# Weight-chunk matmuls on TensorE reordered into paired 64-row tiles over two PSUM banks

A Trainium2 kernel in raw Bass, reviewed for correctness before it was run.

## The reference

~~~python
import jax, jax.numpy as jnp
from jax import lax
import numpy as np
D_MODEL = 2048
BATCH = 1
SEQ = 256
DEPTH = 2
CHUNK = 64
Q_BLOCK = 128
ROPE_THETA = 10000.0
EPS = 1e-6
NEG_INF = -1e30
N_BRANCH = 4
BRANCH_WIDTH = 512
A_GROUPS = 4
A_GROUP_W = 128
A_WIDTH = A_GROUPS * A_GROUP_W
A_BLOCK = 128
B_HEADS = 4
B_Q_RANK = 512
B_KV_RANK = 256
B_NOPE = 128
B_ROPE = 64
B_V = 128
B_WIDTH = B_HEADS * B_V
C_HEADS = 4
C_HEAD_DIM = 128
C_WIDTH = C_HEADS * C_HEAD_DIM
C_IDX_HEADS = 8
C_IDX_DIM = 64
C_TOPK = 256
D_HEADS = 8
D_KV_HEADS = 2
D_HEAD_DIM = 64
D_WIDTH = D_HEADS * D_HEAD_DIM
D_WINDOW = 128
D_WINDOW_CHUNKS = D_WINDOW // CHUNK
IN_SPLITS = (
    ("a_u", A_WIDTH), ("a_v", A_WIDTH), ("a_z", A_WIDTH),
    ("b_cq", B_Q_RANK), ("b_ckv", B_KV_RANK), ("b_kr", B_ROPE), ("b_z", B_WIDTH),
    ("c_q", C_WIDTH), ("c_k", C_HEAD_DIM), ("c_v", C_HEAD_DIM),
    ("c_iq", C_IDX_HEADS * C_IDX_DIM), ("c_ik", C_IDX_DIM), ("c_iw", C_IDX_HEADS), ("c_z", C_WIDTH),
    ("d_q", D_WIDTH), ("d_k", D_KV_HEADS * D_HEAD_DIM), ("d_v", D_KV_HEADS * D_HEAD_DIM), ("d_z", D_WIDTH),
    ("gate", N_BRANCH * D_MODEL),
)
IN_WIDTH = sum(w for _, w in IN_SPLITS)
kernel_name = "chunk_causal_hybrid_gated_parallel_mixers"
def rmsnorm(x, g):
    x32 = x.astype(jnp.float32)
    y = x32 * lax.rsqrt(jnp.mean(x32 * x32, axis=-1, keepdims=True) + EPS) * g.astype(jnp.float32)
    return y.astype(x.dtype)
def layernorm(x, g):
    x32 = x.astype(jnp.float32)
    mu = jnp.mean(x32, axis=-1, keepdims=True)
    xc = x32 - mu
    y = xc * lax.rsqrt(jnp.mean(xc * xc, axis=-1, keepdims=True) + EPS) * g.astype(jnp.float32)
    return y.astype(x.dtype)
def rope_tables(seq, dim):
    inv = 1.0 / (ROPE_THETA ** (jnp.arange(0, dim, 2, dtype=jnp.float32) / dim))
    ang = jnp.arange(seq, dtype=jnp.float32)[:, None] * inv[None, :]
    return jnp.cos(ang), jnp.sin(ang)
def apply_rope(x, cos, sin):
    x1, x2 = jnp.split(x.astype(jnp.float32), 2, axis=-1)
    c = cos[None, :, None, :]
    s = sin[None, :, None, :]
    return jnp.concatenate([x1 * c - x2 * s, x1 * s + x2 * c], axis=-1).astype(x.dtype)
def split_columns(proj):
    offs = np.cumsum([w for _, w in IN_SPLITS])[:-1].tolist()
    parts = jnp.split(proj, offs, axis=-1)
    return {name: p for (name, _), p in zip(IN_SPLITS, parts)}
def block_chunk_mask(q0, q1, k1):
    tq = jnp.arange(q0, q1) // CHUNK
    tk = jnp.arange(k1) // CHUNK
    return tk[None, :] <= tq[:, None]
def gmlp_branch(u, v, ln_g, w_s, b_s):
    bsz, s_len, _ = u.shape
    u = jax.nn.gelu(u)
    v = layernorm(jax.nn.gelu(v), ln_g)
    nb = s_len // A_BLOCK
    vb = v.reshape(bsz, nb, A_BLOCK, A_GROUPS, A_GROUP_W)
    pos = jnp.arange(A_BLOCK) // CHUNK
    mask = pos[None, :] <= pos[:, None]
    w = jnp.where(mask[None], w_s, 0.0).astype(v.dtype)
    mixed = jnp.einsum('gts,bnsgc->bntgc', w, vb) + b_s.T.astype(v.dtype)[None, None, :, :, None]
    return u * mixed.reshape(bsz, s_len, A_WIDTH)
def chunk_causal_attention(q, k, v, scale):
    s_len = q.shape[1]
    outs = []
    for i in range(s_len // Q_BLOCK):
        q0, q1 = i * Q_BLOCK, (i + 1) * Q_BLOCK
        sc = jnp.einsum('bthd,bshd->bhts', q[:, q0:q1], k[:, :q1]).astype(jnp.float32) * scale
        sc = jnp.where(block_chunk_mask(q0, q1, q1)[None, None], sc, NEG_INF)
        p = jax.nn.softmax(sc, axis=-1).astype(v.dtype)
        outs.append(jnp.einsum('bhts,bshd->bthd', p, v[:, :q1]))
    return jnp.concatenate(outs, axis=1)
def mla_branch(c_q, c_kv, k_r, q_norm_g, kv_norm_g, w_uq, w_ukv, cos, sin):
    bsz, s_len, _ = c_q.shape
    q = jnp.einsum('bsr,rhd->bshd', rmsnorm(c_q, q_norm_g), w_uq)
    q = jnp.concatenate([q[..., :B_NOPE], apply_rope(q[..., B_NOPE:], cos, sin)], axis=-1)
    kv = jnp.einsum('bsr,rhd->bshd', rmsnorm(c_kv, kv_norm_g), w_ukv)
    k_rope = apply_rope(k_r[:, :, None, :], cos, sin)
    k = jnp.concatenate([kv[..., :B_NOPE],
                         jnp.broadcast_to(k_rope, (bsz, s_len, B_HEADS, B_ROPE))], axis=-1)
    o = chunk_causal_attention(q, k, kv[..., B_NOPE:], (B_NOPE + B_ROPE) ** -0.5)
    return o.reshape(bsz, s_len, B_WIDTH)
def dsa_branch(q, k, v, iq, ik, iw, ik_norm_g, cos_h, sin_h, cos_i, sin_i):
    bsz, s_len, _ = q.shape
    q = apply_rope(q.reshape(bsz, s_len, C_HEADS, C_HEAD_DIM), cos_h, sin_h)
    k = apply_rope(k[:, :, None, :], cos_h, sin_h)[:, :, 0]
    iq = apply_rope(iq.reshape(bsz, s_len, C_IDX_HEADS, C_IDX_DIM), cos_i, sin_i)
    ik = apply_rope(layernorm(ik, ik_norm_g)[:, :, None, :], cos_i, sin_i)[:, :, 0]
    iw = iw.astype(jnp.float32) * (C_IDX_HEADS ** -0.5)
    n_sel = min(C_TOPK, s_len // 4)
    gather = jax.vmap(lambda arr, idx: arr[idx])
    outs = []
    for i in range(s_len // Q_BLOCK):
        q0, q1 = i * Q_BLOCK, (i + 1) * Q_BLOCK
        dots = jnp.einsum('bthd,bsd->bths', iq[:, q0:q1], ik[:, :q1]).astype(jnp.float32)
        score = jnp.einsum('bth,bths->bts', iw[:, q0:q1], jax.nn.relu(dots * C_IDX_DIM ** -0.5))
        score = jnp.where(block_chunk_mask(q0, q1, q1)[None], score, NEG_INF)
        _, idx = lax.top_k(score, min(n_sel, q1))
        ks = gather(k, idx)
        vs = gather(v, idx)
        valid = (idx // CHUNK) <= (jnp.arange(q0, q1) // CHUNK)[None, :, None]
        sc = jnp.einsum('bthd,btkd->bhtk', q[:, q0:q1], ks).astype(jnp.float32) * C_HEAD_DIM ** -0.5
        sc = jnp.where(valid[:, None], sc, NEG_INF)
        p = jax.nn.softmax(sc, axis=-1).astype(vs.dtype)
        outs.append(jnp.einsum('bhtk,btkd->bthd', p, vs))
    return jnp.concatenate(outs, axis=1).reshape(bsz, s_len, C_WIDTH)
def swa_sink_branch(q, k, v, sinks, cos, sin):
    bsz, s_len, _ = q.shape
    nc = s_len // CHUNK
    grp = D_HEADS // D_KV_HEADS
    q = apply_rope(q.reshape(bsz, s_len, D_HEADS, D_HEAD_DIM), cos, sin)
    k = apply_rope(k.reshape(bsz, s_len, D_KV_HEADS, D_HEAD_DIM), cos, sin)
    qc = q.reshape(bsz, nc, CHUNK, D_KV_HEADS, grp, D_HEAD_DIM)
    kc = k.reshape(bsz, nc, CHUNK, D_KV_HEADS, D_HEAD_DIM)
    vc = v.reshape(bsz, nc, CHUNK, D_KV_HEADS, D_HEAD_DIM)
    def band(t):
        tp = jnp.concatenate([jnp.zeros_like(t[:, :D_WINDOW_CHUNKS - 1]), t], axis=1)
        return jnp.concatenate([tp[:, j:j + nc] for j in range(D_WINDOW_CHUNKS)], axis=2)
    kb, vb = band(kc), band(vc)
    key_chunk = jnp.arange(nc)[:, None] - (D_WINDOW_CHUNKS - 1) + jnp.arange(D_WINDOW_CHUNKS)[None, :]
    valid = jnp.repeat(key_chunk >= 0, CHUNK, axis=1)
    sc = jnp.einsum('bcqkgd,bcjkd->bckgqj', qc, kb).astype(jnp.float32) * D_HEAD_DIM ** -0.5
    sc = jnp.where(valid[None, :, None, None, None, :], sc, NEG_INF)
    sink = jnp.broadcast_to(sinks.astype(jnp.float32).reshape(D_KV_HEADS, grp)[None, None, :, :, None, None],
                            sc.shape[:-1] + (1,))
    p = jax.nn.softmax(jnp.concatenate([sc, sink], axis=-1), axis=-1)[..., :-1].astype(vb.dtype)
    o = jnp.einsum('bckgqj,bcjkd->bcqkgd', p, vb)
    return o.reshape(bsz, s_len, D_WIDTH)
def hybrid_layer(x, pre_g, w_in, a_ln_g, a_w_s, a_b_s, b_q_norm_g, b_kv_norm_g, b_w_uq, b_w_ukv,
                 c_ik_norm_g, d_sinks, w_branch, w_out, post_g, rope64, rope128):
    bsz, s_len, _ = x.shape
    h = rmsnorm(x, pre_g)
    pr = split_columns(jnp.einsum('bsd,de->bse', h, w_in))
    cos64, sin64 = rope64
    cos128, sin128 = rope128
    ya = gmlp_branch(pr['a_u'], pr['a_v'], a_ln_g, a_w_s, a_b_s) * jax.nn.silu(pr['a_z'])
    yb = mla_branch(pr['b_cq'], pr['b_ckv'], pr['b_kr'], b_q_norm_g, b_kv_norm_g,
                    b_w_uq, b_w_ukv, cos64, sin64) * jax.nn.silu(pr['b_z'])
    yc = dsa_branch(pr['c_q'], pr['c_k'], pr['c_v'], pr['c_iq'], pr['c_ik'], pr['c_iw'], c_ik_norm_g,
                    cos128, sin128, cos64, sin64) * jax.nn.silu(pr['c_z'])
    yd = swa_sink_branch(pr['d_q'], pr['d_k'], pr['d_v'], d_sinks, cos64, sin64) * jax.nn.silu(pr['d_z'])
    gates = jax.nn.sigmoid(pr['gate'].reshape(bsz, s_len, N_BRANCH, D_MODEL))
    merged = None
    for b, yb_ in enumerate((ya, yb, yc, yd)):
        term = gates[:, :, b] * jnp.einsum('bsw,wd->bsd', yb_, w_branch[b])
        merged = term if merged is None else merged + term
    out = rmsnorm(jnp.einsum('bsd,de->bse', merged, w_out), post_g)
    return x + out
def setup_inputs(seed: int = 0) -> dict:
    key = jax.random.key(seed)
    ks = jax.random.split(key, 16)
    f32 = jnp.float32
    def nrm(k, shape, scale):
        return jax.random.normal(k, shape, f32) * scale
    return {
        "x": nrm(ks[0], (BATCH, SEQ, D_MODEL), 1.0),
        "pre_norm_g": 1.0 + nrm(ks[1], (DEPTH, D_MODEL), 0.02),
        "w_in": nrm(ks[2], (DEPTH, D_MODEL, IN_WIDTH), D_MODEL ** -0.5),
        "a_ln_g": 1.0 + nrm(ks[3], (DEPTH, A_WIDTH), 0.02),
        "a_w_s": nrm(ks[4], (DEPTH, A_GROUPS, A_BLOCK, A_BLOCK), A_BLOCK ** -0.5),
        "a_b_s": 1.0 + nrm(ks[5], (DEPTH, A_GROUPS, A_BLOCK), 0.02),
        "b_q_norm_g": 1.0 + nrm(ks[6], (DEPTH, B_Q_RANK), 0.02),
        "b_kv_norm_g": 1.0 + nrm(ks[7], (DEPTH, B_KV_RANK), 0.02),
        "b_w_uq": nrm(ks[8], (DEPTH, B_Q_RANK, B_HEADS, B_NOPE + B_ROPE), B_Q_RANK ** -0.5),
        "b_w_ukv": nrm(ks[9], (DEPTH, B_KV_RANK, B_HEADS, B_NOPE + B_V), B_KV_RANK ** -0.5),
        "c_ik_norm_g": 1.0 + nrm(ks[10], (DEPTH, C_IDX_DIM), 0.02),
        "d_sinks": nrm(ks[11], (DEPTH, D_HEADS), 0.5),
        "w_branch": nrm(ks[12], (DEPTH, N_BRANCH, BRANCH_WIDTH, D_MODEL), BRANCH_WIDTH ** -0.5),
        "w_out": nrm(ks[13], (DEPTH, D_MODEL, D_MODEL), D_MODEL ** -0.5),
        "post_norm_g": 1.0 + nrm(ks[14], (DEPTH, D_MODEL), 0.02),
    }
def reference(x, pre_norm_g, w_in, a_ln_g, a_w_s, a_b_s, b_q_norm_g, b_kv_norm_g, b_w_uq, b_w_ukv,
              c_ik_norm_g, d_sinks, w_branch, w_out, post_norm_g):
    s_len = x.shape[1]
    rope64 = rope_tables(s_len, 64)
    rope128 = rope_tables(s_len, 128)
    for l in range(DEPTH):
        x = hybrid_layer(x, pre_norm_g[l], w_in[l], a_ln_g[l], a_w_s[l], a_b_s[l],
                         b_q_norm_g[l], b_kv_norm_g[l], b_w_uq[l], b_w_ukv[l],
                         c_ik_norm_g[l], d_sinks[l], w_branch[l], w_out[l], post_norm_g[l],
                         rope64, rope128)
    return x
_drawn_inputs = setup_inputs
def setup_inputs(seed=0):
    import zlib
    import numpy as np
    out = dict(_drawn_inputs(seed))
    spreads = {}
    factors = {'a_ln_g': 3.243, 'a_b_s': 2.791, 'b_q_norm_g': 8.0, 'b_kv_norm_g': 6.114, 'd_sinks': 8.0}
    for name, (base, spread) in spreads.items():
        noise = np.random.default_rng([zlib.crc32(name.encode()), seed]).standard_normal(out[name].shape)
        drawn = base * np.exp(spread * noise) if base else spread * noise
        out[name] = __import__('jax').numpy.asarray(drawn.astype(out[name].dtype))
    for name, factor in factors.items():
        out[name] = (out[name] * factor).astype(out[name].dtype)
    return out
~~~

## The kernel before

This version passed the check below.

Parts that the change does not touch are left out, as marked.

~~~python
from contextlib import ExitStack
import numpy as np
import concourse.bass as bass
from concourse import mybir
F32 = mybir.dt.float32
F32R = mybir.dt.float32r
BF16 = mybir.dt.bfloat16
I32 = mybir.dt.int32
ALU = mybir.AluOpType
ACT = mybir.ActivationFunctionType
AX_X = mybir.AxisListType.X
P = 128
DEPTH, SEQ, D_MODEL = 2, 256, 2048
TT = SEQ // P
KT = D_MODEL // P
CHUNK = 64
N_BRANCH, BW = 4, 512
BKT = BW // P
A_GROUPS = 4
B_HEADS, B_NOPE, B_ROPE, B_V = 4, 128, 64, 128
B_Q_RANK, B_KV_RANK = 512, 256
QW = B_NOPE + B_ROPE
KVW = B_NOPE + B_V
C_HEADS, C_DIM = 4, 128
I_HEADS, I_DIM = 8, 64
N_SEL = SEQ // 4
D_HEADS, D_KV, D_DIM = 8, 2, 64
EPS = 1e-6
NEG = -1e30
TAKEN = -3e38
COL = {}
# ... lines 32 to 37 left out
MIX = _at
KC = 2
NW = 512
MG = 12
MW = MIX // MG
SLOTS = 4
CPG = KT // KC
NG = D_MODEL // NW
GATES = N_BRANCH * NG
LATENT_AT = 9
LATENT = 8
CPB = BKT // KC
CG = CPG + CPB
# ... lines 51 to 53 left out
CHUNKS = OUT0 + NG * CPG
assert MW * MG == MIX and CHUNKS % SLOTS == 0 and LATENT0 % SLOTS == 0 and MW % 2 == 0
LAT_GROUPS = 4
DR_GATE = MG + LAT_GROUPS
DR_OUT = DR_GATE + GATES
DRAINS = DR_OUT + NG
PAIRS = 2
GELU_C, GELU_S = 0.044715, float(np.sqrt(2.0 / np.pi))
PE_STEPS = ([f"hT{b}" for b in range(8)] +
# ... lines 63 to 65 left out
ACT_STEPS = (["gains"] + [f"hT{b}" for b in range(8)] +
# ... lines 67 to 69 left out
DVE_STEPS = (["hT0", "hT1", "xn1", "hT2", "hT3", "xn2", "hT4", "hT5", "xn3", "hT6", "hT7", "rn",
# ... lines 71 to 74 left out
POOL_STEPS = ["mask", "gelu", "kr", "q", "c", "d"]
# ... lines 76 to 84 left out
def trunk(nc, x, pre_norm_g, w_in, a_ln_g, a_w_s, a_b_s, b_q_norm_g, b_kv_norm_g, b_w_uq, b_w_ukv,
          c_ik_norm_g, d_sinks, w_branch, w_out, post_norm_g, tables, masks, out):
    with ExitStack() as ctx:
        def sb(name, shape, dt=F32):
            return ctx.enter_context(nc.sbuf_tensor(name, shape, dt))
        def sem(name):
            return ctx.enter_context(nc.semaphore(name))
# ... lines 92 to 127 left out
        ps = ctx.enter_context(nc.psum_tensor("ps", [P, 8, 512], F32))
# ... lines 129 to 148 left out
        g_ln, g_q, g_kv, g_ik, sink = (gains[:, 0:512], gains[:, 512:1024], gains[:, 1024:1280],
                                       gains[:, 1280:1344], gains[:, 1344:1352])
        def part(name, w, t=slice(None)):
            return proj[:, t, COL[name]:COL[name] + w]
        gelu_arg = wide[:, :, 0:2 * BW]
# ... lines 154 to 174 left out
        def c_place(h, t):
            return (4, h * P) if t == 0 else (5 + h // 2, (h % 2) * 2 * P)
        def pair_place(h, t):
            i = h // 2
            return (4 + h % 2, i * P) if t == 0 else (4 + 2 * (h % 2) + i // 2, (i % 2) * 2 * P)
        def by_bank(place, heads, t):
            banks = {}
# ... lines 182 to 184 left out
        def wslot(buf, slot, shape):
            nk, n = shape
            return buf[:, slot].rearrange("p (k n) -> p k n", k=KC)[:, 0:nk, 0:n]
        def w_shape(j):
            if LATENT0 <= j < LATENT0 + LATENT // 2:
# ... lines 190 to 195 left out
        def load_residual(eng, src, n):
            c = slice(n * NW, (n + 1) * NW)
            eng.dma_start(area[:, :, c], src[0].rearrange("(t p) d -> p t d", p=P)[:, :, c]).then_inc(res_loaded[n], 16)
        block = ctx.enter_context(nc.Block())
        @block.sync
        def _(sp):
# ... lines 202 to 205 left out
            def load(l, j, slot, src):
                sp.wait_ge(lo_done, l * CHUNKS + j + 1)
                sp.dma_start(wslot(raw, slot, src.shape[1:]), src).then_inc(raw_loaded[slot], 16)
            def of(w, l, k0, nk, c0, n):
                return w[bass.ds(l, 1), k0 * P:(k0 + nk) * P, bass.ds(c0, n)].rearrange("a (k p) n -> p (a k) n", p=P)
            with nc.sync.Fori(0, DEPTH, 1) as l:
                def mix_groups(g0, n, j0):
# ... lines 213 to 232 left out
                with nc.sync.Fori(0, GATES // 2, 1) as g2:
                    for h in range(2):
                        for c in range(CG):
                            j = GATE0 + h * CG + c + g2 * (2 * CG)
                            if c < CPG:
                                src = of(w_in, l, KC * c, KC, g2 * (2 * NW) + (MIX + h * NW), NW)
                            else:
                                k0 = KC * (c - CPG)
                                src = w_branch[bass.ds(l, 1), bass.ds(g2 // 2, 1), k0 * P:(k0 + KC) * P,
                                               bass.ds((g2 % 2) * (2 * NW) + h * NW, NW)].rearrange(
                                    "a b (k p) n -> p (a b k) n", p=P)
# ... lines 244 to 251 left out
            for i in range(2):
                c = slice(i * NW // 2, (i + 1) * NW // 2)
                sp.wait_ge(head_ready, 2 * DEPTH + i + 1)
                sp.dma_start(out[0].rearrange("(t p) d -> p t d", p=P)[:, :, c], wide[:, :, c]).then_inc(out_stored, 16)
            for n in range(1, NG):
                for t in range(TT):
                    c = slice(n * NW, (n + 1) * NW)
                    sp.wait_ge(out_ready, (n - 1) * TT + t + 1)
                    sp.dma_start(out[0, t * P:(t + 1) * P, c], wide[:, t, c]).then_inc(out_stored, 16)
            sp.wait_ge(out_stored, (2 + (NG - 1) * TT) * 16)
        @block.gpsimd
        def _(pool):
            links = [0]
            POOL_LINKS = 30
# ... lines 266 to 290 left out
            with nc.gpsimd.Fori(0, DEPTH, 1) as l:
# ... lines 292 to 295 left out
                def store(n):
                    c = slice(n * NW, (n + 1) * NW)
                    if n == 0:
                        pool.wait_ge(head_ready, l * 2 + 2)
                    else:
                        pool.wait_ge(dve_s.sem, dve_s.at(l, f"xn{n}"))
                    pool.sem_inc(pool_waited, 1)
# ... lines 303 to 375 left out
        def _(act):
            def split(l, j, jn=None):
                jn = j if jn is None else jn
                n, s = w_shape(jn), jn % SLOTS
                act.wait_ge(raw_loaded[s], (l * CHUNKS + (j - s)) * (16 // SLOTS) + 16)
# ... lines 381 to 385 left out
            def drain(l, q, dst, seen, scale=1.0):
                act.wait_ge(mm_done, l * CHUNKS + seen + 1 + SLOTS)
                act.activation(dst, bank((q % 2) * 2, 0, dst.shape[-1]), ACT.Copy, scale=scale).then_inc(act_drained, 1)
            def turned_hi(l, name, b, dst, scale=1.0, last=True):
                act.wait_ge(pe_s.sem, pe_s.at(l, name))
                ins = act.activation(dst, bank(b), ACT.Copy, scale=scale)
# ... lines 392 to 407 left out
            with nc.scalar.Fori(0, DEPTH, 1) as l:
# ... lines 409 to 428 left out
                def squares(part, c, step):
# ... lines 430 to 432 left out
                    return last
                squares(0, slice(0, 3 * NW), "xn2")
                input_hi(6)
                input_hi(7)
                splits(l, 7, 8)
                squares(1, slice(3 * NW, D_MODEL), "xn3").then_inc(*act_s.did("ss"))
                with nc.scalar.Fori(0, 2, 1) as i:
                    for h in range(2):
# ... lines 441 to 460 left out
                for g in (6, 7, 8):
# ... lines 462 to 465 left out
                    if g == 8:
                        turned_hi(l, "B1", 6, yT[:, 0, 0, 0:2].rearrange("p k s -> p (k s)"), last=False)
                        turned_hi(l, "B1", 7, yT[:, 0, 0, 2:4].rearrange("p k s -> p (k s)"), last=False)
                        turned_hi(l, "B1", 4, yT[:, 1, 0, 0:2].rearrange("p k s -> p (k s)"))
                    splits(l, j + 5, j + 8)
# ... lines 471 to 511 left out
                for G in range(GATES):
# ... lines 513 to 519 left out
                    if G > 0:
                        act.wait_ge(mm_done, l * CHUNKS + (j - 3) + 1 + SLOTS)
                        if G == 1:
                            act.wait_ge(dve_s.sem, dve_s.at(l, "zD"))
                        else:
                            act.wait_ge(dve_drained, l * DRAINS + DR_GATE + G - 1 + PAIRS)
                        for t in range(TT):
# ... lines 527 to 618 left out
        def _(dve):
            links = [0]
            DVE_LINKS = 135
# ... lines 622 to 627 left out
            def split(l, j, jn=None):
                jn = j if jn is None else jn
                n, s = w_shape(jn), jn % SLOTS
                dve.wait_ge(hi_done, l * CHUNKS + j + 1)
# ... lines 632 to 654 left out
            def mean_square(dst, v, n):
                return dve.tensor_tensor_reduce(gate[:, 0, 0:n], v, v, 1.0 / n, EPS,
                                                ALU.mult, ALU.add, dst)
            def turned_lo(l, name, b, dst, hi, scale=1.0, last=True):
                ins = dve.scalar_tensor_tensor(out=dst, in0=bank(b), scalar=scale, in1=hi.bitcast(F32),
                                               op0=ALU.mult, op1=ALU.subtract)
                if last:
# ... lines 662 to 689 left out
            def residual(n, part=0, parts=1, each=None):
                w = NW // parts
                c = slice(n * NW + part * w, n * NW + (part + 1) * w)
                for t in range(TT):
                    last = dve.scalar_tensor_tensor(out=wide[:, t, c], in0=wide[:, t, c], scalar=rs[:, t:t + 1], in1=area[:, t, c],
# ... lines 695 to 709 left out
            with nc.vector.Fori(0, DEPTH, 1) as l:
# ... lines 711 to 820 left out
                dve.wait_ge(act_s.sem, act_s.at(l, "B1"))
                turned_lo(l, "B1", 6, both(yT[:, 0], 1, 0), both(yT[:, 0], 0, 0), last=False)
                turned_lo(l, "B1", 7, both(yT[:, 0], 1, 2), both(yT[:, 0], 0, 2), last=False)
                turned_lo(l, "B1", 4, both(yT[:, 1], 1, 0), both(yT[:, 1], 0, 0))
                splits(l, j + 5, j + 8)
# ... lines 826 to 887 left out
                def index_score(name, t):
                    width = 128 * (t + 1)
                    dve.wait_ge(act_s.sem, act_s.at(l, name))
                    for h in range(I_HEADS):
                        at = ((h % 2) * I_HEADS // 2 + h // 2) * width
                        prev = mask[:, 1, SEQ - width:SEQ] if h == 0 else idx_score[:, t, 0:width]
                        last = dve.scalar_tensor_tensor(out=idx_score[:, t, 0:width], in0=probT[:, at:at + width],
                                                        scalar=iw[:, t, h:h + 1], in1=prev, op0=ALU.mult, op1=ALU.add)
# ... lines 896 to 899 left out
                def select(name, t, r0, r1):
                    width = 128 * (t + 1)
                    first, dst = idx_score[:, t, 0:width], idx_work[:, t, 0:width]
                    for r in range(r0, r1):
                        src = dst if r else first
                        own_wait()
                        link(dve.max(top[:], src))
# ... lines 907 to 910 left out
                        dve.tensor_scalar(sel[:, t, 0:width], dst, NEG, None, ALU.mult).then_inc(*dve_s.did(name))
                def merge(G, ahead=lambda: None):
                    b, n = G // NG, G % NG
                    dve.wait_ge(act_drained, l * DR_OUT + DR_GATE + G + 1 + PAIRS)
                    dve.wait_ge(mm_done, l * CHUNKS + GATE0 + (G + 1) * CG + SLOTS)
                    cols = wide[:, :, n * NW:(n + 1) * NW]
                    for t in range(TT):
                        dst = cols[:, t] if b == 0 else gate[:, t]
                        last = dve.scalar_tensor_tensor(out=dst, in0=gate[:, t], scalar=1.0, in1=bank(2 + t), op0=ALU.add, op1=ALU.mult)
                    if b > 0:
                        link(last)
                        ahead()
                        last = dve.tensor_tensor(cols, cols, gate[:], ALU.add)
                    last.then_inc(dve_drained, 1)
                for G in range(GATES):
                    j = GATE0 + G * CG
                    splits(l, j, j + 1)
                    if G == 3:
                        select("sel1", 1, 0, 3)
                    if G == 0:
                        dve.wait_ge(act_s.sem, act_s.at(l, "B4"))
                        dve.reciprocal(rinv[:, :, 0:4], sums[:, :, 0:4])
                        dve.wait_ge(pe_s.sem, pe_s.at(l, "B5"))
                        dve.tensor_copy(probT[:, 512:1024], bank(5)).then_inc(*dve_s.did("B5"))
                    splits(l, j + 1, j + 4)
                    if G == 0:
                        drain(l, 15, col(11), j - 1, rn_of_tile)
                    else:
                        merge(G - 1)
                    splits(l, j + 4, j + 5)
                    if G == 0:
                        dve.wait_ge(dve_s.sem, dve_s.at(l, "B5"))
                        attended("B6", part("b_cq", BW), part("b_z", BW), 4, B_HEADS, (0, 1))
                    if G == 1:
                        dve.wait_ge(pe_s.sem, pe_s.at(l, "C1"))
                        dve.tensor_copy(cqT[:, 2:4].rearrange("p k s -> p (k s)"), bank(5))
                        dve.tensor_copy(ciqT[:, 2:4].rearrange("p k s -> p (k s)"), bank(7)).then_inc(*dve_s.did("C1"))
                    if G == 2:
                        index_score("C3", 0)
                    if G == 3:
                        select("sel1", 1, 3, 6)
                    if G == 4:
                        maxima("C5", "C5max", c_place, C_HEADS, (0, 1), C_DIM ** -0.5)
                    if G == 5:
                        attended("C7", part("c_q", BW), part("c_z", BW), 4, C_HEADS, (0, 1))
                    if G == 6:
                        dve.wait_ge(pe_s.sem, pe_s.at(l, "D1"))
                        dve.tensor_copy(dqT[:, 2:4].rearrange("p k s -> p (k s)"), bank(5))
                        dve.tensor_copy(dkT.rearrange("p j s -> p (j s)"), bank(6)).then_inc(*dve_s.did("D1"))
                    if G == 7:
                        dve.wait_ge(act_s.sem, act_s.at(l, "D2"))
                        link(dve.tensor_tensor(sums[:, 0], sums[:, 0], ex[:, 0], ALU.add))
                        dve.reciprocal(rinv[:, 0], sums[:, 0])
                        dve.wait_ge(pe_s.sem, pe_s.at(l, "D4"))
                        dve.tensor_copy(probT[:, 512:1024], bank(5)).then_inc(*dve_s.did("D4"))
                    if G == 8:
                        sink_maxima("D3", "D3max", 1)
                    if G == 9:
                        attended("D6b", part("d_q", BW), part("d_z", BW), 4, D_HEADS, (1,))
                    splits(l, j + 5, j + 8)
                    if G == 0:
                        times_silu("zC", "c_z")
                    if G == 2:
                        select("sel0", 0, 0, 8)
                    if G == 3:
                        select("sel1", 1, 6, 8)
                    splits(l, j + 8, j + 10)
                    if G in (0, 5, 9):
                        y_turned({0: "yB", 5: "yC", 9: "yD"}[G], {0: 1, 5: 0, 9: 1}[G], 0.25)
                    if G == 0:
                        times_silu("zD", "d_z")
                    if G == 2:
                        index_score("C4", 1)
                    if G == 4:
                        dve.wait_ge(act_s.sem, act_s.at(l, "C5"))
                        dve.reciprocal(rinv[:, :, 0:4], sums[:, :, 0:4])
                        dve.wait_ge(pe_s.sem, pe_s.at(l, "C6"))
                        dve.tensor_copy(probT[:, 512:1024], bank(5)).then_inc(*dve_s.did("C6"))
                        dve.wait_ge(dve_s.sem, dve_s.at(l, "C6"))
                    if G == 6:
                        sink_maxima("D2", "D2max", 0)
                    if G == 7:
                        dve.wait_ge(dve_s.sem, dve_s.at(l, "D4"))
                        attended("D6a", part("d_q", BW), part("d_z", BW), 6, D_HEADS, (0,))
                    if G == 8:
                        dve.wait_ge(act_s.sem, act_s.at(l, "D3"))
                        link(dve.tensor_tensor(sums[:, 1], sums[:, 1], ex[:, 1], ALU.add))
                        dve.reciprocal(rinv[:, 1], sums[:, 1])
                        dve.wait_ge(pe_s.sem, pe_s.at(l, "D5"))
                        for b in range(2, 4):
                            last = dve.tensor_copy(probT[:, b * 512:(b + 1) * 512], bank(4 + b))
                        last.then_inc(*dve_s.did("D5"))
                        dve.wait_ge(dve_s.sem, dve_s.at(l, "D5"))
                    if G == GATES - 1:
                        dve.wait_ge(act_s.sem, act_s.at(l, "M0"))
                        for i in range(4):
                            turned_lo(l, "M0", 4 + i, both(lhs, 1, 2 * i), both(lhs, 0, 2 * i), last=(i == 3))
                j = OUT0
                splits(l, j, j + 2)
                merge(GATES - 1, lambda: splits(l, j + 2, j + 3))
                dve.wait_ge(act_s.sem, act_s.at(l, "M1"))
                for i in range(2):
                    turned_lo(l, "M1", 4 + i, both(lhs, 1, 8 + 2 * i), both(lhs, 0, 8 + 2 * i), last=(i == 1))
                splits(l, j + 3, j + 5)
                dve.wait_ge(act_s.sem, act_s.at(l, "M2"))
                for i in range(2):
                    turned_lo(l, "M2", 6 + i, both(lhs, 1, 12 + 2 * i), both(lhs, 0, 12 + 2 * i), last=(i == 1))
                splits(l, j + 5, j + 8)
                def out_drain(n):
                    dve.wait_ge(mm_done, l * CHUNKS + OUT0 + (n + 1) * CPG + SLOTS)
                    dve.wait_ge(post_loaded, l * 16 + 16)
                    c, b0 = slice(n * NW, (n + 1) * NW), (n % 2) * 2
                    dve.tensor_tensor(wide[:, 1, c], bank(b0 + 1), post_g[:, c], ALU.mult).then_inc(*dve_s.did(f"og{n}"))
                    dve.wait_ge(act_s.sem, act_s.at(l, f"sq{n}0"))
                    dve.tensor_tensor(wide[:, 0, c], bank(b0), post_g[:, c], ALU.mult).then_inc(dve_drained, 1)
                for n in range(1, NG):
                    j = OUT0 + n * CPG
                    splits(l, j, j + 4)
                    out_drain(n - 1)
                    splits(l, j + 4, j + 8)
                def last_group(t):
                    return dve.tensor_tensor(wide[:, t, 3 * NW:], bank(2 + t), post_g[:, 3 * NW:], ALU.mult)
                dve.wait_ge(act_s.sem, act_s.at(l, "sq30"))
                last_group(0)
                link(dve.tensor_reduce(ms[:, 0:TT], sq[:, :, 0:NG - 1], AX_X, ALU.add))
                link(dve.tensor_scalar(ms[:, 0:TT], ms[:, 0:TT], 1.0 / D_MODEL, EPS, ALU.mult, ALU.add))
                dve.wait_ge(act_s.sem, act_s.at(l, "sq31"))
                link(dve.scalar_tensor_tensor(out=ms[:, 0:TT], in0=sq[:, :, NG - 1], scalar=1.0 / D_MODEL, in1=ms[:, 0:TT],
                                              op0=ALU.mult, op1=ALU.add))
                link(rsqrt(TT))
                stream_head(l * 16 + 32)
                last_group(1).then_inc(dve_drained, 1)
                assert dve_s.n == len(DVE_STEPS)
            assert links[0] == DVE_LINKS, links[0]
            for n in range(1, NG):
                if n == NG - 1:
                    dve.wait_ge(dve_drained, DEPTH * DRAINS + PAIRS)
                dve.wait_ge(res_loaded[n], DEPTH * 16 + 16)
                residual(n, each=out_ready)
        @block.tensor
        def _(pe):
            def chunk(l, j, jn, left, k0, nk, n, b0, first, last):
                s = jn % SLOTS
                pe.wait_ge(lo_done, l * CHUNKS + j + 1 + SLOTS)
                wh, wl = wslot(w_hi, s, (nk, n)), wslot(w_lo, s, (nk, n))
                for k in range(nk):
                    for t in range(TT):
                        hi, lo = (left[:, i, k0 + k, t * P:(t + 1) * P] for i in range(2))
                        o = bank(b0 + t, 0, n)
                        a, z = first and k == 0, last and k == nk - 1
                        pe.matmul(o, hi, wh[:, k], start=a, stop=False)
                        pe.matmul(o, hi, wl[:, k], start=False, stop=False)
                        mm = pe.matmul(o, lo, wh[:, k], start=False, stop=z)
                mm.then_inc(mm_done, 1)
            def chunks(l, j0, left, n, b0, a, b, total=CPG):
                for c in range(a, b):
                    chunk(l, j0 + c, j0 + c, left, KC * c, KC, n, b0, c == 0, c == total - 1)
            def pair_free(l, q):
                pe.wait_ge(act_drained, l * DR_OUT + q + 1 + PAIRS)
                pe.wait_ge(dve_drained, l * DRAINS + q + 1 + PAIRS)
            def turn(b, col, src):
                n = src.shape[-1]
                return pe.transpose(ps[0:n, b, col:col + P], src, ident)
            def turn_y(name, src, b0=4):
                for k in range(BKT):
                    for t in range(TT):
                        last = turn(b0 + k // 2, (k % 2) * SEQ + t * P, src[:, t, k * P:(k + 1) * P])
                last.then_inc(*pe_s.did(name))
            def turn_heads(b0, src, n):
                for k in range(n):
                    for t in range(TT):
                        last = turn(b0 + k // 2, (k % 2) * SEQ + t * P, src[:, t, k * P:(k + 1) * P])
                return last
            def seen(step, name):
                pe.wait_ge(step.sem, step.at(l, name))
            def scores(t, heads, place, m, *parts):
                width = 128 * (t + 1)
                for b, hs in by_bank(place, heads, t):
                    pe.matmul(bank(b, 0, len(hs) * width), identb, m.unsqueeze(1).to_broadcast([P, len(hs), width]),
                              start=True, stop=True)
                for part in parts:
                    mm = products(t, heads, place, part)
                return mm
            def products(t, heads, place, part):
                width = 128 * (t + 1)
                for h in range(heads):
                    b, a = place(h, t)
                    q, k = part(h, t, width)
                    mm = pe.matmul(bank(b, a, width), q, k, start=False, stop=True, skip_group_check=True)
                return mm
            def half(h):
                return slice((h % 2) * 64, (h % 2 + 1) * 64)
            def turn_prob(t, heads, b0, at):
                width = 128 * (t + 1)
                i = 0
                for h in range(heads):
                    for k in range(t + 1):
                        last = turn(b0 + i // 4, (i % 4) * P, prob[:, at + h * width + k * P:at + h * width + (k + 1) * P])
                        i += 1
                return last
            def weigh(t, heads, b, at, d, value):
                for h in range(heads):
                    for k in range(t + 1):
                        i = h * (t + 1) + k
                        mm = pe.matmul(bank(b, h * d, d), probT[:, at + i * P:at + (i + 1) * P], value(k, h),
                                       start=(k == 0), stop=(k == t))
                return mm
            def keep_clock(n):
                for i in range(n):
                    pe.matmul(bank(7), ident, tabs[:], start=True, stop=True)
            pe.wait_ge(consts_loaded, 48)
            pe.transpose(ps[:, 0, 0:40], gain_rows, tabs[0:40, 0:40]).then_inc(gcols_turned, 1)
            pe.wait_ge(gcols_turned, 2)
            with nc.tensor.Fori(0, DEPTH, 1) as l:
                for c in range(CPG):
                    if c in (0, 1, 3, 5):
                        n = (c + 1) // 2
                        for b in (2 * n, 2 * n + 1):
                            if n == 0:
                                pe.wait_ge(head_ready, l * 2 + b + 1)
                            else:
                                seen(dve_s, f"xn{n}")
                            if b >= 4:
                                seen(dve_s, f"hT{b - 4}")
                            for i in range(2):
                                for t in range(TT):
                                    k = 2 * b + i
                                    last = turn(4 + b % 4, i * SEQ + t * P, wide[:, t, k * P:(k + 1) * P])
                            last.then_inc(*pe_s.did(f"hT{b}"))
                        if n == 0:
                            keep_clock(1)
                    seen(dve_s, f"hT{c}")
                    chunk(l, c, c, lhs, KC * c, KC, MW, 0, c == 0, c == CPG - 1)
                with nc.tensor.Fori(0, 2, 1) as i:
                    for h in range(2):
                        if h == 1:
                            pe.wait_ge(act_drained, i * 2 + (l * DR_OUT + 1 + PAIRS))
                            pe.wait_ge(dve_drained, i * 2 + (l * DRAINS + 1 + PAIRS))
                        else:
                            pe.wait_ge(act_drained, i * 2 + (l * DR_OUT + PAIRS))
                            pe.wait_ge(dve_drained, i * 2 + (l * DRAINS + PAIRS))
                        for c in range(CPG):
                            chunk(l, i * (2 * CPG) + ((1 + h) * CPG + c), (1 + h) * CPG + c, lhs, KC * c, KC, MW,
                                  2 * ((1 + h) % 2), c == 0, c == CPG - 1)
                for g in range(5, 9):
                    j = g * CPG
                    b0 = 2 * (g % 2)
                    if g == 5:
                        pe.wait_ge(aw_loaded, l * 32 + 32)
                        for i in range(A_GROUPS):
                            last = turn(4, i * P, a_w[:, i // 2, (i % 2) * P:(i % 2 + 1) * P])
                        last.then_inc(*pe_s.did("A1"))
                    if g == 7:
                        seen(dve_s, "vn")
                        for t in range(TT):
                            for i in range(A_GROUPS):
                                mm = pe.matmul(bank(4 + t, i * P, P), a_wT[:, i], part("a_v", BW, t)[:, i * P:(i + 1) * P],
                                               start=True, stop=True)
                        mm.then_inc(*pe_s.did("A2"))
                    if g == 8:
                        seen(dve_s, "Bn")
                        seen(dve_s, "A2")
                        turn_heads(6, part("b_cq", BW), 4)
                        turn_heads(4, part("b_ckv", B_KV_RANK), 2).then_inc(*pe_s.did("B1"))
                    pair_free(l, g - 2)
                    chunks(l, j, lhs, MW, b0, 0, CPG)
                seen(dve_s, "B1")
                j = LATENT0
                for h in range(2):
                    pair_free(l, 7 + h)
                    n = B_HEADS * QW // 2
                    b0 = 2 * ((9 + h) % 2)
                    for c in range(2):
                        chunk(l, j, j, yT[:, 0], KC * c, KC, n, b0, c == 0, c == 1)
                        j += 1
                for h in range(2):
                    pair_free(l, 9 + h)
                    n = B_HEADS * KVW // 2
                    b0 = 2 * ((11 + h) % 2)
                    for c in range(2):
                        chunk(l, j, j, yT[:, 1], c, 1, n, b0, c == 0, c == 1)
                        j += 1
                for g in range(9, MG):
                    j = LATENT0 + LATENT + (g - 9) * CPG
                    q = g + LAT_GROUPS
                    b0 = 2 * (q % 2)
                    if g == 9:
                        turn_y("yA", part("a_u", BW))
                    if g == 10:
                        seen(act_s, "yA")
                        seen(dve_s, "yA")
                        seen(pool_s, "kr")
                        pair_free(l, 12)
                        kv = lat_kv.rearrange("p t (h w) -> p t h w", h=B_HEADS)
                        for h in range(B_HEADS):
                            for t in range(TT):
                                turn(6 + h // 2, (h % 2) * SEQ + t * P, kv[:, t, h, 0:B_NOPE])
                        for t in range(TT):
                            last = turn(4, t * P, kr_twice[:, t])
                        last.then_inc(*pe_s.did("B3k"))
                    if g == 11:
# ... lines 1212 to 1223 left out
                    if g == 10:
# ... lines 1225 to 1228 left out
                        for h in range(B_HEADS):
                            for t in range(TT):
                                turn(5 + h // 2, (h % 2) * SEQ + t * P, qs[:, t, h, 0:B_NOPE])
                        turn_heads(7, q_rope, 2).then_inc(*pe_s.did("B3q"))
                    if g == 11:
# ... lines 1234 to 1237 left out
                for G in range(GATES):
# ... lines 1239 to 1251 left out
                    if G == 2:
                        seen(act_s, "C2")
                        def index(t):
                            width = 128 * (t + 1)
                            for h in range(I_HEADS):
                                b, a = pair_place(h, t)
                                mm = pe.matmul(bank(b, a, width), ciqT[half(h), h // 2, t * P:(t + 1) * P],
                                               cikT[half(h), 0, 0:width], start=True, stop=True)
                            return mm
                        index(0).then_inc(*pe_s.did("C3"))
                    if G == 4:
# ... lines 1263 to 1291 left out
                    if G == 0:
                        pair_free(l, DR_GATE - 2)
                    else:
                        pe.wait_ge(act_drained, l * DR_OUT + DR_GATE + G + PAIRS)
                    chunks(l, j, lhs, NW, 0, 0, 5)
# ... lines 1297 to 1299 left out
                    if G == 1:
                        seen(act_s, "C1")
                        seen(dve_s, "C1")
                        for t in range(TT):
                            turn(4, t * P, part("c_k", C_DIM, t))
                        for t in range(TT):
                            last = turn(4, SEQ + t * P, ik_twice[:, t])
                        last.then_inc(*pe_s.did("C2"))
                    if G == 2:
# ... lines 1309 to 1340 left out
                    if G == 0:
                        pair_free(l, DR_GATE - 1)
                    else:
                        pe.wait_ge(dve_drained, l * DRAINS + DR_GATE + G + PAIRS)
                    chunks(l, j + CPG, yT[:, b % 2], NW, 2, 0, CPB, CPB)
                seen(dve_s, "M0")
                turn_heads(4, wide[:, :, 2 * NW:3 * NW], 4).then_inc(*pe_s.did("M1"))
                for n in range(NG):
                    if n == 0:
                        pe.wait_ge(act_drained, l * DR_OUT + DR_OUT + PAIRS)
                    elif n == 1:
                        pe.wait_ge(dve_drained, l * DRAINS + DR_OUT + PAIRS)
                    else:
                        seen(act_s, f"sq{n - 2}1")
                        pe.wait_ge(dve_drained, l * DRAINS + DR_OUT + n - 1 + PAIRS)
# ... lines 1356 to 1366 left out
                    elif n < NG - 1:
                        chunks(l, j, lhs, NW, b0, 0, CPG)
                    else:
                        chunks(l, j, lhs, NW, b0, 0, CPG - 1)
                        c = CPG - 1
                        pe.wait_ge(lo_done, (l + 1) * CHUNKS + SLOTS)
                        wh, wl = (wslot(w, (j + c) % SLOTS, (KC, NW)) for w in (w_hi, w_lo))
                        for t in range(TT):
                            for k in range(KC):
                                hi, lo = (lhs[:, i, KC * c + k, t * P:(t + 1) * P] for i in range(2))
                                pe.matmul(bank(b0 + t), hi, wh[:, k], start=False, stop=False)
                                pe.matmul(bank(b0 + t), hi, wl[:, k], start=False, stop=False)
                                mm = pe.matmul(bank(b0 + t), lo, wh[:, k], start=False, stop=k == KC - 1)
                            mm.then_inc(*(pe_s.did("out3") if t == 0 else (mm_done, 1)))
                keep_clock(4)
                assert pe_s.n == len(PE_STEPS)
# ... lines 1383 to 1399 left out
_INS = ["x", "pre_norm_g", "w_in", "a_ln_g", "a_w_s", "a_b_s", "b_q_norm_g", "b_kv_norm_g", "b_w_uq", "b_w_ukv",
        "c_ik_norm_g", "d_sinks", "w_branch", "w_out", "post_norm_g"]
def kernel(**inputs):
    import concourse.bacc as _bacc
    from concourse.bass_utils import run_bass_kernel_spmd as _run
    nc = _bacc.Bacc("TRN2", target_bir_lowering=False, num_devices=1)
    arrays, args = {}, []
    tab, masks = constants()
    for name, a in [(n, np.ascontiguousarray(inputs[n])) for n in _INS] + [("tables", tab), ("masks", masks)]:
        arrays[f"in_{name}_dram"] = a
        args.append(nc.dram_tensor(f"in_{name}_dram", a.shape, mybir.dt.from_np(a.dtype), kind="ExternalInput").ap())
    args.append(nc.dram_tensor("out_0_dram", (1, SEQ, D_MODEL), F32, kind="ExternalOutput").ap())
# ... lines 1412 to 1415 left out
~~~

## The change

The routine that multiplies one streamed weight chunk now cuts the contraction into two 64-row halves of the PE array. The two halves run side by side on different token tiles, hence different PSUM banks, and swap banks in a second turn so that each bank receives both halves. The aim is to let one half load its stationary operand while the other streams. The three split-precision products, the semaphore counts and the drained results stay as they were.

~~~diff
--- before.py
+++ after.py
@@ -1052,16 +1052,18 @@
             def chunk(l, j, jn, left, k0, nk, n, b0, first, last):
                 s = jn % SLOTS
                 pe.wait_ge(lo_done, l * CHUNKS + j + 1 + SLOTS)
                 wh, wl = wslot(w_hi, s, (nk, n)), wslot(w_lo, s, (nk, n))
-                for k in range(nk):
-                    for t in range(TT):
-                        hi, lo = (left[:, i, k0 + k, t * P:(t + 1) * P] for i in range(2))
-                        o = bank(b0 + t, 0, n)
-                        a, z = first and k == 0, last and k == nk - 1
-                        pe.matmul(o, hi, wh[:, k], start=a, stop=False)
-                        pe.matmul(o, hi, wl[:, k], start=False, stop=False)
-                        mm = pe.matmul(o, lo, wh[:, k], start=False, stop=z)
+                for turn in range(2):
+                    for k in range(nk):
+                        for kind in range(3):
+                            for r in (range(2) if turn == 0 else (1, 0)):
+                                t = r if turn == 0 else 1 - r
+                                part = slice(r * 64, (r + 1) * 64)
+                                a = first and turn == 0 and k == 0 and kind == 0
+                                z = last and turn == 1 and k == nk - 1 and kind == 2
+                                mm = pe.matmul(bank(b0 + t, 0, n), left[part, kind // 2, k0 + k, t * P:(t + 1) * P],
+                                               (wl if kind == 1 else wh)[part, k], start=a, stop=z, skip_group_check=True)
                 mm.then_inc(mm_done, 1)
             def chunks(l, j0, left, n, b0, a, b, total=CPG):
                 for c in range(a, b):
                     chunk(l, j0 + c, j0 + c, left, KC * c, KC, n, b0, c == 0, c == total - 1)
~~~

## The check

The check is the build for the chip, then a run in the instruction-level simulator with its race detector on. The run must end, and the outputs must be finite and agree with the reference within bounds. The ways it can end:

A. it passes
B. a data race: two accesses to the same memory (SBUF, PSUM or DRAM) that nothing orders, a PSUM bank conflict among them
C. a semaphore race: a wait that different increments can meet, or an increment or clear that is not ordered with a wait and can change what the wait sees
D. deadlock or hang: instructions wait on each other for ever, whether the build finds the cycle, the simulator stops, or the run times out
E. NaN or inf turns up in an output or on the way
F. wrong values: finite, but they differ from the reference by more than the check allows
G. a read of memory that was never written or still holds another tile's data, or an access out of bounds
H. the build refuses the kernel: no space, an operand or instruction that the hardware rules do not allow, or a check of the builder such as low-precision accumulation
I. the chip stops the program with an error

## The review, before the run

**Coverage.** In turn 0, `t = r`: rows 0–63 feed bank `b0` and rows 64–127 feed `b0+1`. In turn 1, `t = 1 - r`: r=1 feeds `b0` and r=0 feeds `b0+1`. Each bank therefore gets both halves of every `k`.

`kind` 0, 1, 2 gives hi·wh, hi·wl, lo·wh (`kind // 2` is 0, 0, 1), the same three products as before. A chunk with nk=2 issues 24 half-height matmuls in place of 12 full ones. The nk=1 latent chunks work the same way.

**Flags.** `a` holds for turn 0, k=0, kind 0 on both r, so each bank sees exactly one start, on its first write. Output M is 128, so the start clears all four quadrants. `z` falls on the last write of each bank. Later chunks pass `first=False` and accumulate.

**Names and shapes.** `turn` and `part` become locals of `chunk`, so the outer helpers `turn()` and `part()` are untouched, and `chunk` calls neither. Stationary [64,128] and moving [64,n] start at the same partition, 0 or 64.

**Semaphores.** There is still one `mm.then_inc(mm_done, 1)` per chunk, on the last matmul issued (r=0, t=1). The Trainium skill's TensorE page says matmuls complete in program order across row tiles, so this covers the preceding r=1 matmul too. `index(0).then_inc(...)` in the passing version already relies on that. The `lo_done` wait and the release of weight slots are unchanged.

**Bank reuse against ACT and DVE.** Every `pair_free`, `act_drained` or `dve_drained` wait precedes the whole chunk. Touching `b0+1` earlier than before crosses no wait.

**Row-tile bank conflict.** The skill's PSUM page warns that two row tiles writing one bank and quadrant at once collide.
- Inside a turn the halves use different banks.
- At the turn boundary the order is (r0,b0), (r1,b0+1), (r1,b0), (r0,b0+1). The third needs row group 1, so it starts after the second has streamed. The first started earlier with the same N and has finished. The fourth starts after the third, when the second is done.
- At a chunk boundary, (r1,b0), (r0,b0+1) is followed by (r0,b0), (r1,b0+1), and the same argument holds.
- The reversed `(1, 0)` order is what makes this work; with (0,1), r0 could enter `b0+1` just before r1 left it.

This is ordering by FIFO and equal length, with no semaphore. A detector that treats row tiles as unordered could object. Earlier half-row code (`pair_place`) kept the two halves in separate banks within a pass, so it sets no precedent for this handover.

**Builder rules.** Half-row operands at partition 64 already appear in `ciqT[half(h), ...]`. `hi.bitcast(F32)` suggests the chunk operands are F32R, and whether that dtype was already used at half height is not shown. The skill ties float32r to a forced column group, which M=128 satisfies; it states no row restriction.

**Group check.** `chunk` now passes `skip_group_check=True`, but the hand-written last output chunk still issues `pe.matmul(bank(b0 + t), hi, wh[:, k], start=False, stop=False)` without it. If the flag also hides the opening start from the checker, these matmuls would continue a group it never saw. If it only suppresses the complaint, they are fine. The PSUM written-bits are correct either way.

**Numerics.** Only the order of fp32 accumulation changes. The top-k selection sees rounding-level differences of the kind already tolerated against the reference.

**Initialisation.** There are no new buffers or reads; every bank is started before it is accumulated.

**Least trusted place:** the bank handover between row tiles at the turn boundary, followed by F32R at half height and the unskipped last chunk. The first is closed by issue order; F32R at half height shows no rule being broken.

A 0.54, B 0.17, C 0.01, D 0.02, E 0.01, F 0.05, G 0.02, H 0.14, I 0.04

Forecast: A

## The result

The version failed with a data race.

~~~text
PsumBankConflict: PSUM bank conflict (core 0): PE WRITE(ps) and the earlier PE WRITE(ps) both use PSUM bank 0, partitions 0-31, and nothing orders them: the earlier instruction is PE instruction #21 and engine PE is only synchronized with PE instructions through #5. PSUM collision: two Tensor Engine matmuls from different row tiles (stationary operands at SBUF partitions 0 and 64, tiling mode 64x128) write the same PSUM bank quadrant (partitions 0-127 and 0-127) without ordering. The PE array runs different row tiles of one tiling mode concurrently; on trn2 this is NRT error 1004 (PSUM_COLLISION) at 4 or more fp32 columns per matmul and silently wrong sums at 1-2 columns. Order the two with a semaphore wait, or put them on different banks. (neuron-cc's scheduler fences such pairs, in a pass concourse does not run; Tile serializes the accesses to each PSUM bank.)
Prior Instruction I-5661 :  PE Matmult out=[dt.float32@ps_set:[[4096, 128], [1, 502]]] in=[dt.float32r@w_hi_set+512:[[4096, 64], [1, 502]], dt.float32r@lhs_set+4352:[[8192, 64], [1, 128]]] start_tensor_calc=False stop_tensor_calc=False tile_size=(64, 128) tile_position=(0, 0) 
Current Instruction I-5663 :  PE Matmult out=[dt.float32@ps_set:[[4096, 128], [1, 502]]] in=[dt.float32r@w_hi_set+262144:[[4096, 64], [1, 502]], dt.float32r@lhs_set+524288:[[8192, 64], [1, 128]]] start_tensor_calc=False stop_tensor_calc=False tile_size=(64, 128) tile_position=(64, 0) 
  Fil
~~~

## Why

**The fault.** The new `chunk` sends both row tiles of the PE array into both PSUM banks of a pair, with no wait at the point where the tiles swap banks. In turn 0, `t = r`: rows 0–63 write `bank(b0)` and rows 64–127 write `bank(b0 + 1)`. In turn 1, `t = 1 - r` with r running `(1, 0)`: rows 64–127 write `bank(b0)` and rows 0–63 write `bank(b0 + 1)`. The only wait in `chunk` is `pe.wait_ge(lo_done, l * CHUNKS + j + 1 + SLOTS)`, before the first matmul.

**Decoding the two instructions.**
- One row of `lhs` is 8192 elements. With k stride 256 and hi/lo stride 4096, offset 4352 = 4096 + 256 is the low part, k=1, t=0, partition 0.
- `w_hi_set+512` is slot 0, k=1. So I-5661 is turn 0, k=1, kind=2, r=0, in bank 0.
- `lhs_set+524288` is 64 × 8192: partition 64, high part, k=0, t=0.
- `w_hi_set+262144` is 64 × 4096: partition 64, slot 0, k=0. So I-5663 is turn 1, k=0, kind=0, r=1, also in bank 0.
- The one matmul between them is turn 0, k=1, kind=2, r=1, in bank 1. This is the turn boundary exactly.

**The number 21.** Counting PE matmuls and transposes from the start gives the gains transpose (1), `hT0` (4), `hT1` (4) and `keep_clock(1)` (1), which is ten. Turn 0 of the first chunk has twelve matmuls, and the r=0 matmul of its last pair is the eleventh of them, so it is #21.

The last `hT0` transpose is #5. That fits "only synchronized with PE instructions through #5": `seen(dve_s, f"hT{c}")` with c=0 is the wait that leads back to the latest PE work. So this is the first chunk of the first layer.

**Why nothing else orders them.** Program order on PE does not count between writes of different row tiles of one tiling mode to the same bank and quadrant. The message says different row tiles of one tiling mode run concurrently, and it asks for a semaphore wait or different banks. Inside turn 0 the two tiles keep to different banks, so the first possible report is the first matmul of turn 1.

**Other places with the same shape.** The second matmul of turn 1 puts r=0 into `b0 + 1`, where r=1 wrote last. Each further chunk of a group starts with r=0 in `b0`, where r=1 wrote last. The chunk's `lo_done` wait concerns a weight slot; no line shown makes it wait for the chunk just before. The run stopped at the first pair, so reports at these places are not run.

**Not the cause.** The start and stop conditions, `skip_group_check=True`, the single `mm_done` increment and the local names `turn` and `part` play no part in this report.

**Repair.** None is shown. The one supported by a run is the earlier loop, with full 128-row matmuls, which passed.

To keep the row tiles with these bank assignments and this order of turns, two orderings are needed, for example with waits (not run):
- an increment on turn 0's last matmul, on a new semaphore, and a wait for it before turn 1;
- a wait for the previous chunk's `mm_done` before turn 0.

A count on the new semaphore must allow for the last chunk of each layer, which is written out by hand and does not call `chunk`. These waits would be real ordering and would not merely silence the check. What they would cost in overlap is not shown.

## On a chip

The tool message and the Trainium skill's PSUM page both say that unordered writes from different row tiles of one tiling mode to one bank and quadrant raise error 1004 at four or more fp32 columns; here there are 502. Whether these matmuls would really overlap at the handover is not settled: they are issued in an order that separates them if equal-length matmuls finish streaming in turn, and nothing shown was run on a chip.

## The review in hindsight

The review found the right place and chose another letter. It called the bank handover at the turn boundary the least trusted place, wrote "This is ordering by FIFO and equal length, with no semaphore. A detector that treats row tiles as unordered could object", and then settled it with "The first is closed by issue order".

That step assumed that timing between two row tiles counts as ordering. The check has a race detector, and the review had itself cited the page's warning about two row tiles in one bank. The same page says software must ensure the synchronization between row tiles. Reading `chunk` for a wait between the two turns finds none.

Its remark that the `pair_place` code keeps the halves in separate banks within a pass was correct and pointed the same way: the passing code it examined gave no precedent for a handover without a wait. Its doubt about F32R at half height did not stop the run before this report, where both instructions appear as float32r with 64-row tiles. Its doubt about the unskipped last chunk is not settled.

## What to carry to other kernels

When a matmul is split into row tiles, list for each PSUM bank which tile wrote it last and which writes it next. If the tile changes within one tiling mode, look for a semaphore wait between the two that depends on the earlier write's completion, or an explicit drain (a wait on something else, such as `lo_done` here, does not order them); PE program order and equal lengths do not satisfy the checker. Examine every boundary where the assignment rotates: inside the routine, and between one call and the next. Separate banks for the two tiles within a pass do not cover the swap.
